# A change to a kernel

A Trainium2 kernel in Tile. Each change is traced through the code before it is run; then its result is given, and at the end why.

## The inputs

From the reference program:

~~~python
D_MODEL = 1024
BATCH = 1
SEQ = 256
DEPTH = 2
GRID_W = 64
CTX_LEN = 256
EPS = 1e-6
CONV_WIDTH = 512
CONV_K = 3
DA_HEADS = 4
DA_HEAD_DIM = 64
DA_V_DIM = 2 * DA_HEAD_DIM
DA_WIDTH = DA_HEADS * DA_V_DIM
EVEN_IN = 3 * CONV_WIDTH + 3 * DA_WIDTH
EVEN_MIX = CONV_WIDTH + DA_WIDTH
Q_BLOCK = 128
ROPE_BASE = 10000.0
LRU_WIDTH = 1024
LRU_BLOCKS = 8
LRU_BLOCK = LRU_WIDTH // LRU_BLOCKS
LRU_CONV_K = 4
LRU_C = 8.0
N_GROUPS = 4
EXPERTS_PER_GROUP = 4
N_EXPERTS = N_GROUPS * EXPERTS_PER_GROUP
D_EXPERT = 512
TOP_K = 2
N_EVEN = (DEPTH + 1) // 2
N_ODD = DEPTH // 2
kernel_name = "hybrid_conv_diffattn_rglru_hmoe_dit"
~~~

The reference program's inputs, by name, type and shape:

~~~text
x: float32 [1, 256, 1024]
c: float32 [1, 1024]
ctx: float32 [1, 256, 1024]
c_ctx: float32 [1024]
ada_w: float32 [2, 1024, 6144]
ada_b: float32 [2, 6144]
norm_mix: float32 [2, 1024]
norm_ffn: float32 [2, 1024]
ev_w_in: float32 [1, 1024, 3072]
ev_conv_w: float32 [1, 3, 512]
ev_conv_b: float32 [1, 512]
ev_q_norm: float32 [1, 64]
ev_k_norm: float32 [1, 64]
ev_lam_q1: float32 [1, 64]
ev_lam_k1: float32 [1, 64]
ev_lam_q2: float32 [1, 64]
ev_lam_k2: float32 [1, 64]
ev_sub_norm: float32 [1, 128]
ev_w_out: float32 [1, 1024, 1024]
od_w_in: float32 [1, 1024, 2048]
od_conv_w: float32 [1, 2, 4, 1024]
od_conv_b: float32 [1, 2, 1024]
od_w_a: float32 [1, 2, 8, 128, 128]
od_b_a: float32 [1, 2, 1024]
od_w_x: float32 [1, 2, 8, 128, 128]
od_b_x: float32 [1, 2, 1024]
od_lam: float32 [1, 2, 1024]
od_w_out: float32 [1, 1024, 1024]
moe_w_grp: float32 [2, 1024, 4]
moe_b_grp: float32 [2, 4]
moe_w_rt: float32 [2, 1024, 4, 4]
moe_b_rt: float32 [2, 4, 4]
moe_w_gate: float32 [2, 16, 1024, 512]
moe_w_up: float32 [2, 16, 1024, 512]
moe_w_down: float32 [2, 16, 512, 1024]
~~~

## The kernel

This version passes the check below. Parts that the changes do not touch are left out, as marked.

~~~python
import math
from collections import deque
from contextlib import ExitStack, nullcontext
import concourse.bass as bass
import concourse.tile as tile
from concourse import mybir
from concourse._compat import with_exitstack
F = mybir.dt.float32
R = mybir.dt.float32r
BF = mybir.dt.bfloat16
I32 = mybir.dt.int32
AF = mybir.ActivationFunctionType
ALU = mybir.AluOpType
AX = mybir.AxisListType.X
D = 1024
KD = 8
NT = 4
NU = 23
NP = 7
EPS = 1e-6
NE = 16
NL = 2
CAP0 = 128
CAP1 = 64
BIG = 4096
SPILL0 = 4
SPILL1 = 3
HEADS = 4
HD = 64
LAM0 = 0.8 - 0.6 * math.exp(-0.3 * 0)
@with_exitstack
def backbone(ctx: ExitStack, tc: tile.TileContext, a: dict, out: bass.AP):
    nc = tc.nc
    V, S, G, T = nc.vector, nc.scalar, nc.gpsimd, nc.tensor
    cst = ctx.enter_context(tc.tile_pool(name="cst", bufs=1))
    ps = ctx.enter_context(tc.tile_pool(name="ps", bufs=1, space=bass.MemoryType.PSUM))
    dr = ctx.enter_context(tc.tile_pool(name="dr", bufs=1, space=bass.MemoryType.DRAM))
    def view(t, shape, dt=F):
        n = math.prod(shape[1:])
        if dt != F:
            t = t.bitcast(dt)
        t = t[0:shape[0], 0:n]
        if len(shape) > 2:
            names = "abcd"[:len(shape) - 1]
            t = t.rearrange(f"p ({' '.join(names)}) -> p {' '.join(names)}", **dict(zip(names[1:], shape[2:])))
        return t
    class Ring:
        def __init__(self, pool, name, n, m):
            self.tiles = [pool.tile([128, m], F, name=f"{name}{i}") for i in range(n)]
            self.i = -1
            self.kept = set()
        def next(self, shape, dt=F):
            self.i = (self.i + 1) % len(self.tiles)
            while self.i in self.kept:
                self.i = (self.i + 1) % len(self.tiles)
            return view(self.tiles[self.i], shape, dt)
    zs_ring = Ring(ps, "bz", 4, 512)
    as_ring = Ring(ps, "ba", 4, 512)
    units = deque(range(NU))
    held = {}
    piece_turn = [0]
    def bank(shape, tag="a"):
        return (zs_ring if tag == "z" else as_ring).next(shape)
    def place(tag, n, shape, name, dt):
        m = n * 4 // mybir.dt.size(dt)
        return view(cst.tile([128, m], dt, name=name, tag=tag, bufs=1), shape)
    spare = []
    def piece(shape, name, dt=F):
        if spare:
            spare.append(spare.pop(0))
            return view(spare[-1], shape, dt)
        piece_turn[0] = (piece_turn[0] + 1) % NP
        return place(f"piece{piece_turn[0]}", 512, shape, name, dt)
    def unit(shape, name, dt=F, newest=False):
        i = units.pop() if newest else units.popleft()
        t = place(f"unit{i}", 2048, shape, name, dt)
        held[id(t)] = (t, i)
        return t
    def give(*vs):
        for v in vs:
            units.append(held.pop(id(v))[1])
    smalls = {}
    def small(shape, name, dt=F):
        key = (name, tuple(shape))
        if key not in smalls:
            smalls[key] = cst.tile(shape, dt, name=f"{name}_{len(smalls)}")
        return smalls[key]
# ... lines 88 to 90 left out
    def load_ahead(n=None):
        if n is not None:
            ahead[0] = n
        while todo and todo[0] and len(loaded) < ahead[0] and units:
            key, shape, src = todo.popleft()
            w = unit(shape, "w")
            nc.sync.dma_start(w, src)
            loaded.append((key, w))
    def resume(n):
        assert todo.popleft() is None
        load_ahead(n)
    def wtile(key):
        if not loaded:
            load_ahead(1)
        k, w = loaded.popleft()
        assert k == key, (k, key)
        load_ahead()
        return w
    def used(*ws):
        give(*ws)
        load_ahead()
    turn = [0]
    def lo_engine():
        turn[0] += 1
        return G if turn[0] % 6 == 0 else V
    def split(hi, lo, src, eng=None, first=None):
        if first is None:
            S.activation(hi, src, AF.Copy)
        else:
            first.tensor_copy(hi, src)
        (eng or lo_engine()).tensor_sub(lo, src, hi.bitcast(F))
    def parts_of_w(newest=False):
        return [unit([128, 2, 2, 512], "wsp", R, newest) for _ in range(2)]
    def split_w(w, eng=None, first=None, p=None):
        p = p or parts_of_w()
        for i in range(2):
            split(p[i][:, 0], p[i][:, 1], w[:, 2 * i:2 * i + 2], eng[i] if isinstance(eng, tuple) else eng, first)
        used(w)
        return p
    def chunk(p, k):
        return [p[k // 2][:, i, k % 2] for i in range(2)]
    final = [None]
    def mm3(o, l, r, start, stop):
        T.matmul(o, l[0], r[0], start=start, stop=False)
        T.matmul(o, l[0], r[1], start=False, stop=False)
        final[0] = T.matmul(o, l[1], r[0], start=False, stop=stop)
    def part(t, k):
        return [h[k // 4][:, k % 4] for h in t]
    def tokens_by(actT, key, nb):
        o = [bank([128, 512], "z") for _ in range(nb)]
        for k0 in range(0, KD, 4):
            p = split_w(wtile((*key, k0)))
            for kk in range(4):
                k = k0 + kk
                at = part(actT, k)
                for b in range(nb):
                    mm3(o[b], [t[:, b * 128:(b + 1) * 128] for t in at], chunk(p, kk), k == 0, k == KD - 1)
                if kk % 2:
                    used(p[kk // 2])
        return o
    def split_cols(w, m, eng=None):
        p = unit([128, 2, KD, 128], "wsp", R)
        for k0 in (0, 4):
            split(p[:, 0, k0:k0 + 4], p[:, 1, k0:k0 + 4], w[:, k0:k0 + 4, m * 128:(m + 1) * 128], eng)
        return p
    def rows_by(actT, key, cols, between=lambda: None):
        w = wtile(key)
        o = None
        for m in range(2):
            p = split_cols(w, m)
            if m == 1:
                used(w)
            if m * cols % 512 == 0:
                o = bank([128, 512], "z")
            r = o[:, m * cols % 512:m * cols % 512 + cols]
            for k in range(KD):
                mm3(r, [p[:, i, k] for i in range(2)], [t[:, 0:cols] for t in part(actT, k)], k == 0, k == KD - 1)
                if k == 3:
                    between()
            used(p)
            between()
            yield r
    evict_turn = [0]
    def evict(dst, src):
        evict_turn[0] += 1
        if evict_turn[0] % 2:
            S.activation(dst, src, AF.Copy)
        else:
            V.tensor_copy(dst, src)
    pi = piece([128, 128], "pi", I32)
    G.iota(pi, pattern=[[1, 128]], base=0, channel_multiplier=-1)
    ident = cst.tile([128, 128], F, name="ident")
    V.tensor_scalar(ident, pi, 0.0, None, op0=ALU.is_equal)
    before = cst.tile([128, 128], BF, name="before")
    V.tensor_scalar(before, pi, 0.0, None, op0=ALU.is_gt)
    ones_bf = cst.tile([128, 128], BF, name="ones_bf")
    V.memset(ones_bf, 1.0)
    slot0 = cst.tile([128, 128], F, name="slot0")
    G.iota(slot0, pattern=[[1, 128]], base=0, channel_multiplier=0, allow_small_or_imprecise_dtypes=True)
    slot1 = cst.tile([128, 2, 64], F, name="slot1")
    def set_slot1():
        G.iota(slot1, pattern=[[BIG, 2], [1, 64]], base=0, channel_multiplier=0, allow_small_or_imprecise_dtypes=True)
    set_slot1()
    fld = cst.tile([128, 2, NT, 3], F, name="fld")
    tok = cst.tile([128, NT], F, name="tok")
# ... lines 196 to 200 left out
    def load_x(s):
        n = ("x", "ctx")[s]
        xt[s] = unit([128, 2, D], "x" + n)
        nc.sync.dma_start(xt[s], a[n].rearrange("o (b p) d -> p (o b) d", p=128))
    def xb(b):
        return xt[b // 2][:, b % 2]
    cT = cst.tile([128, KD, 2], F, name="cT")
    nc.sync.dma_start(cT, a["cT"])
    normT = cst.tile([128, 2, KD], F, name="normT")
    nc.sync.dma_start(normT, a["normT"])
    def w_ada(l, g, ks=range(KD)):
        todo.extend((("ada", l, g, k), [128, 2048], a["ada_w"][l, k * 128:(k + 1) * 128, g * 2048:(g + 1) * 2048])
                    for k in ks)
    def w_half(key, src):
        todo.extend(((*key, k0), [128, 4, 512], src[:, k0:k0 + 4]) for k0 in (0, 4))
    def w_rows(key, src):
        todo.append((key, [128, KD, 256], src))
    def w_first(l, es):
        for n in ("wg", "wu"):
            for k0 in (0, 4):
                todo.extend(((n, l, e, k0), [128, 4, 512], a[n][l, e][:, k0:k0 + 4]) for e in es)
    def w_second(l, es):
        for h in range(2):
            todo.extend((("wd", l, e, h), [128, 4, 512], a["wd"][l, e, h]) for e in es)
    w_ada(0, 0)
    for t, n in enumerate("qkv"):
# ... lines 227 to 259 left out
    def constants():
        r = {}
        def load(n, shape, src, t=None):
            r[n] = cst.tile(shape, F, name=n) if t is None else view(t, shape)
            nc.sync.dma_start(r[n], src)
        def rows(n, m):
            return bass.AP(tensor=a[n].tensor, offset=a[n].offset, ap=[[0, 128], [1, m]])
        t = unit([128, 8, 256], "ev")
        q = t[:, 4]
# ... lines 269 to 278 left out
    sT = cst.tile([128, KD, 32], F, name="sT")
# ... lines 280 to 282 left out
    AT, BT = [[cst.tile([128, 2, KD], F, name=f"{n}{l}") for l in range(2)] for n in ("AT", "BT")]
    vectors = [None]
    def ada(l, g, late=False):
# ... lines 286 to 288 left out
        def biases():
            r = piece([128, 512], "vectors")
            V.memset(r, 0.0)
            for s in range(2):
                G.dma_start(r[s::32], a["ada_b"][l, g * 2048:(g + 1) * 2048].rearrange("(j c) -> j c", j=4))
            if g != 2:
                return r, None
            gains = piece([64, 512], "gains")
            V.memset(gains, 0.0)
            for s in range(2):
                G.dma_start(gains[s::32], a["norm_ffn"][l].rearrange("(j c) -> j c", j=2))
            return r, gains
        for k in range(KD):
# ... lines 302 to 304 left out
            for j in range(4):
                T.matmul(m[32 * j:32 * j + 32], sT[:, k], w[:, j * 512:(j + 1) * 512],
                         start=(k == 0), stop=(k == KD - 1), tile_position=(0, 32 * j))
            used(w)
            if k < KD - 1:
                yield
# ... lines 311 to 315 left out
        if g:
# ... lines 317 to 323 left out
            rows[l, g] = dr.tile([2, 4, 512], F, name=f"rows{l}{g}")
# ... lines 325 to 327 left out
    def run(steps):
        for _ in steps:
            pass
    def mixer_scales(l):
        p = bank([128, 4, 128])
        for c in range(4):
            T.transpose(p[:, c], vectors[0][:, c * 128:(c + 1) * 128], ident)
        A = cst.tile([128, 2, KD], F, name=f"A{l}")
        B = cst.tile([128, 2, KD], F, name=f"B{l}")
        for s in range(2):
            for h in range(2):
                V.tensor_copy(B[:, s, 4 * h:4 * h + 4], p[:, :, 32 * h + s])
                V.scalar_tensor_tensor(A[:, s, 4 * h:4 * h + 4], p[:, :, 64 + 32 * h + s], 1.0,
                                       normT[:, l, 4 * h:4 * h + 4], op0=ALU.add, op1=ALU.mult)
        scales[l] = A, B
    def row_tile(t, l, v, s):
        src = rows[l, v // 2][s, 2 * (v % 2):2 * (v % 2) + 2]
        nc.sync.dma_start(t, bass.AP(tensor=src.tensor, offset=src.offset, ap=[[0, 128], [1, D]]))
    def gate_rows(l, v, ns):
        t = unit([128, 2, D], "gates")
        for s in range(ns):
            row_tile(t[:, s], l, v, s)
        return t
    cl = cst.tile([128, 2, KD, 4], F, name="cl")
    warmed = small([128, 1], "warmed")
    def warm(f, after):
        with tc.issue_after(after.ins):
            S.activation(warmed, ident[:, 0:1], f)
    def rsqrt(dst, ss, n, shape, tag="", tmp=None):
        v, y, t = tmp or [small(shape, "rs_" + i + tag) for i in "vyt"]
        V.tensor_scalar(v, ss, 1.0 / n, EPS, op0=ALU.mult, op1=ALU.add)
        sqrt = S.activation(y, v, AF.Sqrt)
        V.reciprocal(y, y)
        V.tensor_mul(t, y, y)
        V.tensor_mul(t, t, v)
        V.tensor_scalar(t, t, -0.5, 1.5, op0=ALU.mult, op1=ALU.add)
        V.tensor_mul(dst, y, t)
        return sqrt
    def normed(s, ss):
        for b in (2 * s, 2 * s + 1):
            S.activation(piece([128, D], "sq", BF), xb(b), AF.Square, accum_out=ss[:, b:b + 1])
        r = small([128, 2], f"rstd{s}")
        rsqrt(r, ss[:, 2 * s:2 * s + 2], float(D), [128, 2], f"x{s}")
        xn = unit([128, 2, D], "xn")
        for b in range(2):
            V.tensor_scalar(xn[:, b], xb(2 * s + b), r[:, b:b + 1], None, op0=ALU.mult)
        return xn
    def pair_T(xn, k):
        p = bank([128, 2, 256])
        for i in range(2):
            for b in range(2):
                T.transpose(p[:, i, b * 128:(b + 1) * 128], xn[:, b, (k + i) * 128:(k + i + 1) * 128], ident)
        return p
    def first_norm():
        ss = small([128, NT], "ss")
        xT = []
        for s in range(2):
            xn = normed(s, ss)
            give(xt[s])
            xT.append(unit([128, KD, 256], "xT"))
            for k in range(0, KD, 2):
                evict(xT[s][:, k:k + 2], pair_T(xn, k))
            give(xn)
        return xT
    def first_T(xT):
        tiles = [[unit([128, 4, 512], "hT", R) for _ in range(2)] for _ in range(2)]
        hT = [[[t[:, :, s * 256:(s + 1) * 256] for t in h] for h in tiles] for s in range(2)]
        A, B = scales[0]
# ... lines 396 to 407 left out
    def second_T(ready):
# ... lines 409 to 412 left out
        for s in range(2):
# ... lines 414 to 417 left out
            for k in range(0, KD, 2):
                p = pair_T(xn, k)
                h = piece([128, 2, 256], "hk") if s else whole[:, k:k + 2]
                A, B = [[t[:, s, k + i:k + i + 1] for i in range(2)] for t in scales[1]]
# ... lines 422 to 426 left out
    def add_gated(b, h, y, g):
        hs = slice(h * 512, (h + 1) * 512)
        t = piece([128, 512], "gy")
        V.tensor_mul(t, y, g[:, hs])
        V.tensor_add(xb(b)[:, hs], xb(b)[:, hs], t)
    def out_proj(mixT, key, nb, gates, then):
        for h in range(2):
            ws = [split_w(wtile((key, h, k0))) for k0 in (0, 4)]
            for b in range(nb):
                y = bank([128, 512], "z")
                for k in range(KD):
                    mm3(y, [t[:, b * 128:(b + 1) * 128] for t in part(mixT, k)],
                        chunk(ws[k // 4], k % 4), k == 0, k == KD - 1)
                add_gated(b, h, y, gates[:, b // 2])
                if h and b:
                    then(b - 1)
            used(*ws[0], *ws[1])
        then(nb - 1)
    def even_mixer(xT):
        load_ahead(5)
        hT = first_T(xT)
        cg, sg = [view(consts["ev"][:, 2 + i], [128, 2, 2, HD]) for i in range(2)]
        for t in range(2):
            gb = qkg[:, t:t + 1, :].to_broadcast([128, 2, HD])
# ... lines 451 to 453 left out
        def heads(t, banks):
            raw = unit([128, NT, 512], "raw")
            ss, r, *tmp = [view(consts["ev"][:, 5], [128, 5, NT, 8])[:, i] for i in range(5)]
            for b, p in enumerate(banks):
                S.activation(raw[:, b], p, AF.Copy)
# ... lines 459 to 477 left out
        def headsT(raw):
            tT = [unit([128, HEADS, 512], "qT", R) for _ in range(2)]
            for h in range(HEADS):
                p = bank([128, 512])
                for b in range(NT):
                    T.transpose(p[:, b * 128:(b + 1) * 128], raw[:, b, h * 128:(h + 1) * 128], ident)
                split(tT[0][:, h], tT[1][:, h], p, V)
            give(raw)
            return tT
# ... lines 487 to 489 left out
        lam = small([128, 4], "lam")
        pr = piece([128, HD], "lpr")
        for i in range(2):
            V.scalar_tensor_tensor(pr, lamv[:, 2 * i], 1.0, lamv[:, 2 * i + 1], op0=ALU.mult, op1=ALU.mult,
                                   accum_out=lam[:, i:i + 1])
        with tc.issue_after(exps[0].ins):
# ... lines 496 to 504 left out
        for b, p in enumerate(tokens_by(hT, ("v",), NT)):
            evict(v[:, b], p)
        kT = headsT(kraw)
        outa = unit([128, 4, 512], "outa")
        ob = unit([128, NT, 512], "ob")
        def scores(h, b):
# ... lines 511 to 515 left out
            for m in range(2):
                mm3(sp[m][:, 0:nk], [t[64 * m:64 * m + 64, h, b * 128:(b + 1) * 128] for t in qT],
                    [t[64 * m:64 * m + 64, h, k0:512] for t in kT], True, True)
            for m in range(2):
# ... lines 520 to 528 left out
        def values(st):
            h, b, nk, e, mx, (p, o) = st
            k0 = 512 - nk
            for c in range(nk // 128):
                T.transpose(p[:, c * 128:(c + 1) * 128], e[:, c * 128:(c + 1) * 128], ident)
            wT = piece([128, 512], "wT")
            S.activation(wT[:, 0:nk], p[:, 0:nk], AF.Copy)
            for c in range(nk // 128):
                T.matmul(o[:, 0:128], wT[:, c * 128:(c + 1) * 128], v[:, k0 // 128 + c, h * 128:(h + 1) * 128],
                         start=(c == 0), stop=(c == nk // 128 - 1))
            V.tensor_scalar(ob[:, b, h * 128:(h + 1) * 128], o[:, 0:128], mx[:, 6:7], None, op0=ALU.mult)
        def attention():
            st = None
            for h in range(HEADS):
                for b in range(NT):
                    nx = scores(h, b)
                    if st is not None:
                        values(st)
                    st = nx
                    yield
            values(st)
            yield
        run(ada(1, 1))
        att = attention()
        it = (o for i in range(6) for o in rows_by(hT, ("conv", i), 512, lambda: next(att, None)))
        for m in range(4):
            o = next(it)
# ... lines 556 to 596 left out
    def moe_rows(l, ns):
        AB = []
        for s in range(ns):
            t = unit([128, 2, D], "AB")
            row_tile(t[:, 0], l, 4, s)
            row_tile(t[:, 1], l, 3, s)
            AB.append(t)
        return AB
    def router(l, ns):
# ... lines 606 to 613 left out
            T.matmul(p[:, s], ident[0:2, s:s + 1].to_broadcast([2, 128]), both, start=True, stop=True)
            V.tensor_add(rc[:, s], p[:, s], br[:, l])
        for s in range(ns):
            V.tensor_mul(wa[s], wr, AT[l][:, s, :, None].to_broadcast([128, KD, 20]))
        return wa, rc
    def moe_norm(nb, tag, AB, parts, each=lambda b, h: None):
        wa, rc = parts
        h2, ts, last = [], [], []
        lg = small([128, nb, 20], "lg")
        ss = small([128, NT], "ss2")
        def logits(b):
            xT = []
            for c0 in (0, 4):
                p = bank([128, 4, 128], tag)
                for c in range(4):
                    T.transpose(p[:, c], xb(b)[:, (c0 + c) * 128:(c0 + c + 1) * 128], ident)
                xT.append(piece([128, 4, 128], "x2T"))
                evict(xT[-1], p)
            lp = bank([128, 20], tag)
            for c in range(KD):
                T.matmul(lp, xT[c // 4][:, c % 4], wa[b // 2][:, c], start=(c == 0), stop=(c == KD - 1))
            S.activation(piece([128, D], "sq", BF), xb(b), AF.Square, accum_out=ss[:, b:b + 1])
            r = small([128, 1], f"rstd{b}")
            rsqrt(r, ss[:, b:b + 1], float(D), [128, 1], f"m{b}")
            V.scalar_tensor_tensor(lg[:, b], lp, r, rc[:, b // 2], op0=ALU.mult, op1=ALU.add)
            return r
        def norm(b, r):
            if b % 2 == 0:
                ts.append(unit([128, 2, D], "h2"))
            h = ts[b // 2][:, b % 2]
            for i in range(2):
                c = slice(512 * i, 512 * i + 512)
                V.scalar_tensor_tensor(h[:, c], xb(b)[:, c], r, AB[b // 2][:, 0, c], op0=ALU.mult, op1=ALU.mult)
                (G if i else V).tensor_add(h[:, c], h[:, c], AB[b // 2][:, 1, c])
            h2.append(h)
            each(b, h)
        def step(b):
            r = logits(b)
            if b < nb - 1:
                norm(b, r)
            else:
                last.append(r)
        def rest():
            norm(nb - 1, last[0])
            give(*AB)
        return step, h2, ts, lg, rest
    def first_max(e, nb, oh, f, tag):
        m = small([128, nb], "fm_m" + tag)
        V.tensor_reduce(m, e, axis=AX, op=ALU.max)
        V.tensor_tensor(oh, e, m[:, :, None].to_broadcast([128, nb, 4]), op=ALU.is_lt)
        io4 = slot0[:, None, 0:4].to_broadcast([128, nb, 4])
        V.scalar_tensor_tensor(oh, oh, 64.0, io4, op0=ALU.mult, op1=ALU.add)
        V.tensor_reduce(f, oh, axis=AX, op=ALU.min)
        V.tensor_tensor(oh, io4, f[:, :, None].to_broadcast([128, nb, 4]), op=ALU.is_equal)
        return m
    def route(nb, lg, cap):
        goh = small([128, nb, 4], "goh")
        gf = small([128, nb], "gf")
        gm = first_max(lg[:, :, 0:4], nb, goh, gf, "g")
        gx = small([128, nb, 4], "gx")
        V.tensor_tensor(gx, lg[:, :, 0:4], gm[:, :, None].to_broadcast([128, nb, 4]), op=ALU.subtract)
        S.activation(gx, gx, AF.Exp)
        psel = small([128, nb], "psel")
        V.tensor_reduce(psel, gx, axis=AX, op=ALU.add)
        V.reciprocal(psel, psel)
        es = small([128, nb, 4], "es")
        et = piece([128, nb, 4, 4], "et")
        V.tensor_mul(et, lg[:, :, 4:20].rearrange("p b (g e) -> p b e g", g=4),
                     goh[:, :, None, :].to_broadcast([128, nb, 4, 4]))
        V.tensor_reduce(es, et, axis=AX, op=ALU.add)
        eoh = small([128, 2, nb, 4], "eoh")
        ef = small([128, 2, nb], "ef")
        m1 = first_max(es, nb, eoh[:, 0], ef[:, 0], "a")
        e2 = small([128, nb, 4], "e2")
        V.scalar_tensor_tensor(e2, eoh[:, 0], -1e30, es, op0=ALU.mult, op1=ALU.add)
        m2 = first_max(e2, nb, eoh[:, 1], ef[:, 1], "b")
        oh = piece([128, 2, nb, 16], "oh")
        for i in range(2):
            V.tensor_mul(oh[:, i].rearrange("p b (g e) -> p b g e", g=4),
                         goh[:, :, :, None].to_broadcast([128, nb, 4, 4]),
                         eoh[:, i, :, None, :].to_broadcast([128, nb, 4, 4]))
        Mb = small([128, nb, 16], "Mb", BF)
        V.tensor_add(Mb, oh[:, 0], oh[:, 1])
        pp = bank([128, nb + 1, 16])
        for b in range(nb + 1):
            for c in range(min(b + 1, nb)):
                T.matmul(pp[:, b], before if c == b else ones_bf, Mb[:, c], start=(c == 0), stop=(c == min(b, nb - 1)))
        pos = small([128, 2, nb], "pos")
        tmp = piece([128, 2, nb, 16], "rtmp")
        V.tensor_mul(tmp, oh, pp[:, None, 0:nb].to_broadcast([128, 2, nb, 16]))
        V.tensor_reduce(pos, tmp, axis=AX, op=ALU.add)
        w = small([128, 2, nb], "wsel")
        d = small([128, nb], "wd")
        V.tensor_sub(d, m2, m1)
        warm(AF.Silu, S.activation(d, d, AF.Exp))
        dn = small([128, nb], "wdn")
        V.tensor_scalar(dn, d, 1.0, None, op0=ALU.add)
        V.reciprocal(dn, dn)
        V.tensor_mul(w[:, 0], dn, psel)
        V.tensor_mul(w[:, 1], w[:, 0], d)
        key = small([128, 2, nb], "key")
        V.scalar_tensor_tensor(key, gf[:, None].to_broadcast([128, 2, nb]), 4.0, ef, op0=ALU.mult, op1=ALU.add)
        V.scalar_tensor_tensor(key, key, float(BIG), pos, op0=ALU.mult, op1=ALU.add)
        mc = small([128, 1], "mc")
        V.tensor_reduce(mc, pp[:, nb], axis=AX, op=ALU.max)
        over = small([128, 4], "over")
        V.tensor_scalar(over, slot0[:, 0:4], 128.0, float(cap), op0=ALU.mult, op1=ALU.add)
        V.tensor_scalar(over, over, mc, None, op0=ALU.is_lt)
        nr = small([128, 1], "nr")
        V.tensor_reduce(nr, over, axis=AX, op=ALU.add)
        nri = small([128, 1], "nri", I32)
        V.tensor_copy(nri, nr)
        return oh, pos, key, w, nri
    def put_parts(dst, p):
        if isinstance(dst, tuple):
            S.activation(dst[0], p, AF.Copy)
            V.tensor_sub(dst[1], p, dst[0].bitcast(F))
        else:
            evict(dst, p)
    def sliced(dst, c):
        return tuple(d[:, c] for d in dst) if isinstance(dst, tuple) else dst[:, c]
    def transposed(dst, src, nk):
        n = min(nk, 4)
        for c0 in range(0, nk, n):
            p = bank([128, n, 128])
            for c in range(n):
                T.transpose(p[:, c], src[:, (c0 + c) * 128:(c0 + c + 1) * 128], ident)
            put_parts(sliced(dst, slice(c0, c0 + n)), p)
        return dst
    def slots_by(actT, srcs, nk, done=used):
        o = bank([128, 512])
        n = 128 // len(srcs)
        for k0 in range(0, nk, 4):
            ws = [get(k0) for get in srcs]
            for k in range(4):
                for i, w in enumerate(ws):
                    T.matmul(o[i * n:(i + 1) * n], actT[:, k0 + k, i * n:(i + 1) * n], w[:, k],
                             start=(k0 + k == 0), stop=(k0 + k == nk - 1))
            done(*ws)
        return o
    silu = [None]
    def act_of(gp, up, gate=None):
        s = piece([128, 512], "silu")
        silu[0] = S.activation(s, gp, AF.Silu)
        t = piece([128, 512], "act")
        if gate is None:
            V.tensor_mul(t, up, s)
        else:
            V.scalar_tensor_tensor(t, up, gate, s, op0=ALU.mult, op1=ALU.mult)
        return t
    def down(t, y, srcs, done=used, then=lambda h: None):
        actT = transposed(piece([128, 4, 128], "actT"), t, 4)
        for h in range(2):
            evict(y[:, h * 512:(h + 1) * 512], slots_by(actT, [s[h] for s in srcs], 4, done))
            then(h)
    def wget(n, l, e):
        return lambda k0: wtile((n, l, e, k0))
    def dget(l, e):
        return [lambda k0, h=h: wtile(("wd", l, e, h)) for h in range(2)]
    def slots_of(key, w, nb, target, off):
        if nb == 2:
            both = piece([128, 2, nb, 128], "S")
            Sl, Sw = both[:, 0], both[:, 1]
        else:
            Sl, Sw = [piece([128, nb, 128], "S") for _ in range(2)]
        ts = piece([128, 4, 128], "St")
        for b in range(nb):
            t = ts[:, b]
            V.tensor_scalar(Sl[:, b], target, key[:, 0, b:b + 1], off, op0=ALU.subtract, op1=ALU.is_equal)
            V.tensor_scalar(t, target, key[:, 1, b:b + 1], off, op0=ALU.subtract, op1=ALU.is_equal)
            V.tensor_scalar(Sw[:, b], Sl[:, b], w[:, 0, b:b + 1], None, op0=ALU.mult)
            V.scalar_tensor_tensor(Sw[:, b], t, w[:, 1, b:b + 1], Sw[:, b], op0=ALU.mult, op1=ALU.add)
            V.tensor_add(Sl[:, b], Sl[:, b], t)
        return Sl, Sw
    def gather_slots(hgT, h2, Sl):
        for c0 in range(0, KD, 4):
            p = bank([128, 4, 128])
            for c in range(4):
                k = c0 + c
                for b, h in enumerate(h2):
                    T.matmul(p[:, c], h[:, k * 128:(k + 1) * 128], Sl[:, b], start=(b == 0), stop=(b == len(h2) - 1))
            put_parts(sliced(hgT, slice(c0, c0 + 4)), p)
    def spill_rounds(l, cap, nb, load, key, w, nri, empty=lambda zeros: None):
        n = nc.values_load(nri[0:1, 0:1], min_val=0, max_val=4, skip_runtime_bounds_check_because="a sum of four compares")
        def keep(*ws):
            pass
        with tc.If(n > 0):
            h2, more = load()
            gates = gate_rows(l, 5, nb // 2)
            buf = unit([128, 4, 512], "buf")
            hy = unit([128, 2, D], "hy")
            hgT, y = hy[:, 0].rearrange("p (k n) -> p k n", k=KD), hy[:, 1]
            places = [unit([128, 4, 512], "places") for _ in range(2)]
            spare.extend(t[:, i] for t in places for i in range(4))
            V.memset(y, 0.0)
            empty(y)
            cur = slot1.rearrange("p a b -> p (a b)")
            V.tensor_scalar(cur, slot0, float(cap), None, op0=ALU.add)
            with tc.For_i(0, n, 1):
                with tc.For_i(0, NE, 1) as e:
                    def dyn(src):
                        def get(k0):
                            nc.sync.dma_start(buf, src.rearrange("o p k f -> (o p) k f")[:, k0:k0 + 4])
                            return buf
                        return get
                    Sl, Sw = slots_of(key, w, nb, cur, 0.0)
                    gather_slots(hgT, h2, Sl)
                    t = act_of(*[slots_by(hgT, [dyn(a[m][l, bass.ds(e, 1)])], KD, keep) for m in ("wg", "wu")])
                    down(t, y, [[dyn(a["wd"][l, bass.ds(e, 1), h]) for h in range(2)]], keep)
                    SwT = transposed(hgT[:, 0:nb], Sw.rearrange("p b n -> p (b n)"), nb)
                    for b in range(nb):
                        for h in range(2):
                            o = bank([128, 512])
                            T.matmul(o, SwT[:, b], y[:, h * 512:(h + 1) * 512], start=True, stop=True)
                            add_gated(b, h, o, gates[:, b // 2])
                    V.tensor_scalar(cur, cur, float(BIG), None, op0=ALU.add)
                V.tensor_scalar(cur, cur, 128.0 - NE * BIG, None, op0=ALU.add)
            set_slot1()
            spare.clear()
            give(gates, buf, hy, *places, *more)
    def moe0(h2, ts, lg, rest, h2d):
        load_ahead(13)
        hg = unit([128, 2, D], "hg")
        G.memset(hg, 0.0)
        rest()
        oh, pos, key, w, nri = route(NT, lg, CAP0)
        V.tensor_copy(fld[:, :, :, 2], w)
        nc.sync.dma_start(wr, a["wr"][:, 1])
        of = piece([128, 2 * NT, NE, 3], "of")
        V.tensor_mul(of, oh.rearrange("p i b e -> p (i b) e")[:, :, :, None].to_broadcast([128, 2 * NT, NE, 3]),
                     fld.rearrange("p i b f -> p (i b) f")[:, :, None, :].to_broadcast([128, 2 * NT, NE, 3]))
        tp = bank([128, NE, 3])
        for i in range(2):
            at = piece([128, NT, 128], "at")
            for b in range(NT):
                V.tensor_scalar(at[:, b], slot0, pos[:, i, b:b + 1], None, op0=ALU.is_equal)
                T.matmul(tp.rearrange("p e f -> p (e f)"), at[:, b], of[:, i * NT + b].rearrange("p e f -> p (e f)"),
                         start=(i + b == 0), stop=(i == 1 and b == NT - 1))
        tid = small([128, NE, 2], "tid", I32)
        V.tensor_scalar(tid, tp[:, :, 0:2], float(BIG), None, op0=ALU.add)
        last = small([128, NL, NT], "last")
        for j in range(NL):
            V.tensor_scalar(last[:, j], slot0[:, 0:NT], -128.0, float(BIG), op0=ALU.mult, op1=ALU.add)
            V.tensor_scalar(last[:, j], last[:, j], tp[:, NE - NL + j, 0:1], None, op0=ALU.add)
        tg = small([128, NE], "tg")
        V.tensor_copy(tg, tp[:, :, 2])
        z = dr.tile([2 * NT * 128, D], F, name="z")
        ys = unit([128, 2, D], "ys")
        G.memset(ys[:, 1], 0.0)
        puts = []
        def scatter(rows, src):
            st = G.indirect_dma_start(
                out=z, out_offset=bass.IndirectOffsetOnAxis(ap=rows, axis=0),
                in_=src, in_offset=None, bounds_check=2 * NT * 128 - 1, oob_is_err=False)
            for q in puts:
                tc.declare_no_dep(st.ins, q.ins, reason="rows of other choices")
            puts.append(st)
        def put(e, i):
            scatter(tid[:, e, 1:2], ys[:, i])
        def empty(zeros):
            row = small([128, 2, NT], "row")
            V.tensor_scalar(row, pos, float(CAP0), float(BIG), op0=ALU.is_lt, op1=ALU.mult)
            V.tensor_add(row, row, fld[:, :, :, 1])
            rowi = small([128, 2, NT], "rowi", I32)
            V.tensor_scalar(rowi, row, float(BIG), None, op0=ALU.add)
            for i in range(2):
                for b in range(NT):
                    scatter(rowi[:, i, b:b + 1], zeros)
        def again():
            t = [unit([128, 2, D], "h2") for _ in range(2)]
            for b in range(NT):
                nc.sync.dma_start(t[b // 2][:, b % 2], h2d[b * 128:(b + 1) * 128])
            return [t[b // 2][:, b % 2] for b in range(NT)], t
        def fetch(e):
            G.indirect_dma_start(out=hg[:, e % 2], out_offset=None, in_=h2d,
                                 in_offset=bass.IndirectOffsetOnAxis(ap=tid[:, e, 0:1], axis=0),
                                 bounds_check=NT * 128 - 1, oob_is_err=False)
        own = piece([128, NT, 128], "own")
        for b in range(NT):
            V.tensor_scalar(own[:, b], slot0, key[:, 0, b:b + 1], None, op0=ALU.is_equal)
            V.scalar_tensor_tensor(own[:, b], slot0, key[:, 1, b:b + 1], own[:, b], op0=ALU.is_equal, op1=ALU.add)
        def first(e):
            hgT = unit([128, 2, KD, 128], "hgT", R)
            parts = (hgT[:, 0], hgT[:, 1])
            if e == 0:
                gather_slots(parts, h2, own)
                give(*ts)
            else:
                transposed(parts, hg[:, e % 2], KD)
            hT = [[hgT[:, i, 0:4], hgT[:, i, 4:8]] for i in range(2)]
            o = [tokens_by(hT, (n, 0, e), 1)[0] for n in ("wg", "wu")]
            give(hgT)
            return act_of(*o, tg[:, e:e + 1])
        def second(e, t):
            at = (piece([128, 4, 128], "actT", R), piece([128, 4, 128], "actT", R))
            transposed(at, t, 4)
            for h in range(2):
                p = split_w(wtile(("wd", 0, e, h)))
                o = bank([128, 512])
                for k in range(4):
                    mm3(o, [a[:, k] for a in at], chunk(p, k), k == 0, k == 3)
                    if k % 2:
                        used(p[k // 2])
                hs = slice(h * 512, (h + 1) * 512)
                if e < NE - NL:
                    evict(ys[:, e % 2, hs], o)
                else:
                    y = yl[e - NE + NL]
                    put_parts((y[:, 0, hs], y[:, 1, hs]), o)
        for j in range(NL):
            put(NE - NL + j, 1)
        for e in range(1, 3):
            fetch(e)
        t = first(0)
        load_ahead(12)
        yl = []
        for e in range(NE):
            t2 = first(e + 1) if e + 1 < NE else None
            if e < NE - 3:
                fetch(e + 3)
            second(e, t)
            t = t2
            if e < NE - NL:
                put(e, e % 2)
            if e == SPILL0 - 1:
                load_ahead(8)
            if e == SPILL0:
                spill_rounds(0, CAP0, NT, again, key, w, nri, empty)
                load_ahead(12)
            if e == NE - NL - 1:
                yl = [unit([128, 2, D], "yl", R) for _ in range(NL)]
        warm(AF.Sqrt, silu[0])
        give(hg, ys)
        gates = gate_rows(0, 5, 2)
        own = unit([128, NL, NT, 128], "own", R)
        for j in range(NL):
            for b in range(NT):
                V.tensor_scalar(own[:, j, b], slot0, last[:, j, b:b + 1], None, op0=ALU.is_equal)
        zt = z.rearrange("(i b p) d -> i b p d", i=2, p=128)
        for b in range(NT):
            zb = unit([128, 2, D], "zb")
            for i in range(2):
                nc.sync.dma_start(zb[:, i], zt[i, b])
            G.tensor_add(zb[:, 0], zb[:, 0], zb[:, 1])
            V.tensor_mul(zb[:, 0], zb[:, 0], gates[:, b // 2])
            V.tensor_add(xb(b), xb(b), zb[:, 0])
            give(zb)
        resume(1)
        def ready(s):
            for b in (2 * s, 2 * s + 1):
                for h in range(2):
                    p = bank([128, 512], "az"[s])
                    for n in range(2 * NL):
                        T.matmul(p, own[:, n // 2, b], yl[n // 2][:, n % 2, h * 512:(h + 1) * 512],
                                 start=(n == 0), stop=(n == 2 * NL - 1))
                    add_gated(b, h, p, gates[:, s])
            if s == 1:
                give(gates, own, *yl)
        return ready
    def moe1(h2, ts, lg, rest):
        nb = 2
        load_ahead(13)
        oh, pos, key, w, nri = route(nb, lg, CAP1)
        rest()
        ys = unit([128, 2, D], "ys")
        hgTs = unit([128, 2, D], "hgT")
        hgTs = hgTs.rearrange("p i (k n) -> p i k n", k=KD)
        SwTs = view(ys[:, 1], [128, 2, nb, 128])
        acc = [[bank([128, 512], "z") for _ in range(2)] for _ in range(nb)]
        def first(pr):
            e = 2 * pr
            Sl, Sw = slots_of(key, w, nb, slot1.rearrange("p a b -> p (a b)"), -float(e * BIG))
            hgT = hgTs[:, pr % 2]
            gather_slots(hgT, h2, Sl)
            SwT = transposed(SwTs[:, pr % 2], Sw.rearrange("p b n -> p (b n)"), nb)
            return SwT, act_of(*[slots_by(hgT, [wget(n, 1, e + i) for i in range(2)], KD) for n in ("wg", "wu")])
        def second(pr, st):
            e = 2 * pr
            SwT, t = st
            y = ys[:, 0]
            def add(h):
                hs = slice(h * 512, (h + 1) * 512)
                for b in range(nb):
                    T.matmul(acc[b][h], SwT[:, b], y[:, hs], start=(pr == 0), stop=(pr == 7))
                if pr == 7:
                    for b in range(nb):
                        add_gated(b, h, acc[b][h], gates[:, 0])
                        nc.sync.dma_start(out[0, b * 128:(b + 1) * 128, hs], xb(b)[:, hs])
            down(t, y, [dget(1, e + i) for i in range(2)], then=add)
        st = first(0)
        for pr in range(NE // 2):
            st2 = first(pr + 1) if pr < 7 else None
            if pr == 7:
                gates = gate_rows(1, 5, 1)
            second(pr, st)
            st = st2
            if pr == SPILL1 - 1:
                load_ahead(8)
            if pr == SPILL1:
                spill_rounds(1, CAP1, nb, lambda: (h2, []), key, w, nri)
                load_ahead(13)
    def decay_rates(after):
        lam = ocw[:, :, :, 7]
        t0, t1, t2, t3 = (cl[:, :, :, i] for i in range(4))
        V.tensor_scalar(t0, lam, -1.0, 0.0, op0=ALU.mult, op1=ALU.max)
        V.tensor_scalar(t1, lam, 0.0, 2.0, op0=ALU.min, op1=ALU.mult)
        V.tensor_sub(t1, t1, lam)
        with tc.issue_after(after.ins):
            S.activation(t1, t1, AF.Exp)
        V.tensor_scalar(t2, t1, 2.0, None, op0=ALU.add)
        t4 = small([128, 2, KD], "sp4")
        V.tensor_copy(t4, t2)
        V.reciprocal(t4, t4)
        V.tensor_mul(t1, t1, t4)
        V.tensor_mul(t2, t1, t1)
        V.memset(t3, 1.0 / 19.0)
        for n in range(17, 0, -2):
            V.tensor_mul(t3, t3, t2)
            V.tensor_scalar(t3, t3, 1.0 / n, None, op0=ALU.add)
        V.tensor_mul(t3, t3, t1)
        V.scalar_tensor_tensor(t0, t3, 2.0, t0, op0=ALU.mult, op1=ALU.add)
        V.tensor_scalar(t1, t0, -8.0, None, op0=ALU.mult)
        V.tensor_scalar(t2, t0, 8.0, None, op0=ALU.mult)
        V.tensor_scalar(t3, t0, -16.0, None, op0=ALU.mult)
    def odd_mixer(ready):
        w = wtile(("u", 0))
        wz = [split_cols(w, m, G) for m in range(2)]
        give(w)
        load_ahead(5)
        tiles, hT, whole = second_T(ready)
        load_ahead(2)
        wax = []
        items = [(way, d) for way in range(2) for d in range(2)]
        us, st = {}, {}
        last = []
        def table(*args, **kw):
            with tc.issue_after(last.pop().ins) if last else nullcontext():
                last.append(S.activation(*args, **kw))
        def z(i, between=lambda: None):
            if i % 2 == 0:
                us[i // 2] = unit([128, 2, 2, 2, 256], "u")
            u = us[i // 2][:, i % 2]
            if i == 0:
                ps = wz
            else:
                w = wtile(("u", i))
                ps = [split_cols(w, m) for m in range(2)]
                used(w)
            o = [bank([128, 2, 256], "z") for _ in range(2)]
            for m, s in ((0, 0), (1, 0), (0, 1), (1, 1)) if i == 0 else ((0, 0), (0, 1), (1, 0), (1, 1)):
                for k in range(KD):
                    mm3(o[m][:, s], [ps[m][:, n, k] for n in range(2)], part(hT[s], k), k == 0, k == KD - 1)
                between()
                if s == 1:
                    used(ps[m])
                    V.tensor_copy(u[:, m, 1], o[m][:, 0])
                    S.activation(u[:, m, 0], o[m][:, 1], AF.Copy)
        def conv(i):
            uc = unit([128, 4, 512], "uc")
            for n, (way, d) in enumerate(items):
                f = 2 * i + d
                c = uc[:, n].rearrange("p (s n) -> p s n", s=2)
                src = us[i // 2][:, i % 2, d]
                if way:
                    src = src[:, :, ::-1]
                for j in range(4):
                    tap = ocw[:, way, f, (j if way else 3 - j):(j if way else 3 - j) + 1]
                    if j == 0:
                        G.tensor_scalar(c, src, tap, ocw[:, way, f, 4:5], op0=ALU.mult, op1=ALU.add)
                    else:
                        V.scalar_tensor_tensor(c[:, :, j:256], src[:, :, 0:256 - j], tap, c[:, :, j:256],
                                               op0=ALU.mult, op1=ALU.add)
            if i % 2:
                give(us[i // 2])
            st[i] = [uc]
        def gate(i):
            uc = st[i][0]
            rr = unit([128, 4, 512], "rr")
            st[i].append(rr)
            for n, (way, d) in enumerate(items):
                f = 2 * i + d
                ii = piece([128, 512], "ii")
                for g, (dst, bi) in enumerate(((rr[:, n], 5), (ii, 6))):
                    p = bank([128, 512])
                    T.matmul(p, wax[g][:, way, f], uc[:, n], start=True, stop=True)
                    table(dst, p, AF.Sigmoid, bias=ocw[:, way, f, bi:bi + 1])
                G.tensor_mul(uc[:, n], uc[:, n], ii)
        def factors(pair):
            for i in pair:
                st[i].append(unit([128, 4, 512], "b"))
        def sums(f, i):
            return st[f // 4 * 2][2][:, f % 4, 256 * i:256 * i + 256]
        def scan(pair):
            each = [(i, n, way, 2 * i + d) for i in pair for n, (way, d) in enumerate(items)]
            for i, n, way, f in each:
                uc, rr, b = st[i]
                table(b[:, n], rr[:, n], AF.Tanh, scale=cl[:, way, f, 2:3])
            yield
            for i, n, way, f in each:
                uc, rr, b = st[i]
                e2 = piece([128, 512], "e2")
                if n % 2:
                    table(e2, rr[:, n], AF.Exp, scale=cl[:, way, f, 3:4])
                table(rr[:, n], rr[:, n], AF.Exp, scale=cl[:, way, f, 1:2])
                if n % 2 == 0:
                    G.tensor_mul(e2, rr[:, n], rr[:, n])
                V.scalar_tensor_tensor(b[:, n], e2, 1.0, b[:, n], op0=ALU.add, op1=ALU.mult)
            yield
            for i, n, way, f in each:
                b = st[i][2]
                table(b[:, n], b[:, n], AF.Sqrt)
            yield
            h0 = {}
            for i, n, way, f in each:
                uc, rr, b = st[i]
                V.tensor_mul(uc[:, n], uc[:, n], b[:, n])
                h = piece([128, 512], "hs")
                V.tensor_tensor_scan(h, rr[:, n], uc[:, n], 0.0, op0=ALU.mult, op1=ALU.add)
                if way == 0:
                    h0[f] = h
                else:
                    V.tensor_add(sums(f, 0), h0[f][:, 256:512], h[:, 256:512][:, ::-1])
            for i in pair:
                give(*st[i][0:2])
            give(st[pair[1]][2])
        ys = []
        def yrows(i):
            w = wtile(("y", i))
            o = bank([128, 2, 256], "z")
            for m in range(2):
                for k in range(KD):
                    T.matmul(o[:, m], w[:, k, m * 128:(m + 1) * 128], whole[:, k], start=(k == 0), stop=(k == KD - 1))
                ys.append(o[:, m])
            used(w)
        def gelu(fs):
            for f in fs:
                table(sums(f, 1), ys[f], AF.Gelu_apprx_tanh)
        z(0)
        wax.extend(wtile(("wax", i)) for i in range(2))
# ... lines 1153 to 1161 left out
        for _ in range(3):
# ... lines 1163 to 1180 left out
        def mix(fs):
            gelu(fs)
            for d in fs:
                V.tensor_mul(sums(d, 1), sums(d, 1), sums(d, 0))
                split(*part(mixT, d), sums(d, 1))
        def outs(k0, order, wps):
            ws = [split_w(wtile(("od_out", h, k0)), first=None if k0 else V, eng=(G, V) if k0 else G, p=p)
                  for h, p in enumerate(wps)]
            for h, b in order:
                for k in range(k0, k0 + 4):
                    mm3(y[b][h], [t[:, b * 128:(b + 1) * 128] for t in part(mixT, k)],
                        chunk(ws[h], k % 4), k == 0, k == KD - 1)
            give(*ws[0], *ws[1])
        steps = scan((2, 3))
        for _ in range(2):
# ... lines 1196 to 1206 left out
        AB = moe_rows(1, 1), router(1, 1)
# ... lines 1208 to 1231 left out
    AB = moe_rows(0, 2), router(0, 2)
    h2d = dr.tile([NT * 128, D], F, name="h2d")
    step, *tokens = moe_norm(NT, "a", *AB, lambda b, h: nc.sync.dma_start(h2d[b * 128:(b + 1) * 128], h))
    out_proj(mixT, "ev_out", NT, g1, step)
    give(*mixT[0], *mixT[1], g1)
    ready = moe0(*tokens, h2d)
    moe1(*odd_mixer(ready))
_OUTS = [((1, 256, 1024), "float32")]
def _layout(i):
    import numpy as np
    def kp(w):
        *lead, n, f = w.shape
        w = w.reshape(*lead, n // 128, 128, f)
        return np.swapaxes(w, -3, -2)
    def halves(w):
        w = kp(w)
        return np.moveaxis(w.reshape(*w.shape[:-1], 2, 512), -2, -4)
    def vec(v):
        v = v.reshape(*v.shape[:-1], v.shape[-1] // 128, 128)
        return np.moveaxis(v, -1, 0)
# ... lines 1252 to 1266 left out
    return {
# ... lines 1268 to 1283 left out
        "od_w_out": halves(i["od_w_out"][0]),
        "wg": kp(i["moe_w_gate"]), "wu": kp(i["moe_w_up"]), "wd": halves(i["moe_w_down"]),
    }
def kernel(**inputs):
# ... lines 1288 to 1294 left out
    for name, v in _layout({k: _np.asarray(v) for k, v in inputs.items()}).items():
        v = _np.ascontiguousarray(v)
        arrays[f"in_{name}_dram"] = v
        args[name] = nc.dram_tensor(f"in_{name}_dram", v.shape, _mybir.dt.from_np(v.dtype), kind="ExternalInput").ap()
    shape, dtype = _OUTS[0]
    out = nc.dram_tensor("out_0_dram", shape, _mybir.dt.from_np(_np.dtype(dtype)), kind="ExternalOutput").ap()
# ... lines 1301 to 1305 left out
~~~

## The check

Each version is built for the chip and then run in the instruction-level simulator with its race detector on. The run must end, and the outputs must be finite and agree with the reference within bounds. A version can fail by a data race, a semaphore race, a deadlock, NaN or inf, wrong values, a read of memory that it has not written, or a refusal by the build. The simulator fills memory that was never written with NaN and refuses most reads of bytes that still belong to an earlier tile. Tile gives a tile its slot at its first write; tiles of one tag take their slots in the order in which the code first writes them, while other ready work may be reordered; a deadlock over slots is found when the kernel is built.

## Change 1, to the kernel above

~~~diff
--- before.py
+++ after.py
@@ -761,11 +761,10 @@
         else:
             V.scalar_tensor_tensor(t, up, gate, s, op0=ALU.mult, op1=ALU.mult)
         return t
-    def down(t, y, srcs, done=used, then=lambda h: None):
+    def down(t, put, srcs, done=used):
         actT = transposed(piece([128, 4, 128], "actT"), t, 4)
         for h in range(2):
-            evict(y[:, h * 512:(h + 1) * 512], slots_by(actT, [s[h] for s in srcs], 4, done))
-            then(h)
+            put(h, slots_by(actT, [s[h] for s in srcs], 4, done))
     def wget(n, l, e):
         return lambda k0: wtile((n, l, e, k0))
     def dget(l, e):
@@ -819,7 +818,7 @@
                     Sl, Sw = slots_of(key, w, nb, cur, 0.0)
                     gather_slots(hgT, h2, Sl)
                     t = act_of(*[slots_by(hgT, [dyn(a[m][l, bass.ds(e, 1)])], KD, keep) for m in ("wg", "wu")])
-                    down(t, y, [[dyn(a["wd"][l, bass.ds(e, 1), h]) for h in range(2)]], keep)
+                    down(t, lambda h, o: evict(y[:, h * 512:(h + 1) * 512], o), [[dyn(a["wd"][l, bass.ds(e, 1), h]) for h in range(2)]], keep)
                     SwT = transposed(hgT[:, 0:nb], Sw.rearrange("p b n -> p (b n)"), nb)
                     for b in range(nb):
                         for h in range(2):
@@ -975,31 +974,32 @@
         load_ahead(13)
         oh, pos, key, w, nri = route(nb, lg, CAP1)
         rest()
-        ys = unit([128, 2, D], "ys")
+        ys = unit([128, 2, D], "ys", R)
         hgTs = unit([128, 2, D], "hgT")
         hgTs = hgTs.rearrange("p i (k n) -> p i k n", k=KD)
-        SwTs = view(ys[:, 1], [128, 2, nb, 128])
+        SwTs = ys.rearrange("p i (j b n) -> p i j b n", j=4, b=nb)
         acc = [[bank([128, 512], "z") for _ in range(2)] for _ in range(nb)]
         def first(pr):
             e = 2 * pr
             Sl, Sw = slots_of(key, w, nb, slot1.rearrange("p a b -> p (a b)"), -float(e * BIG))
             hgT = hgTs[:, pr % 2]
             gather_slots(hgT, h2, Sl)
-            SwT = transposed(SwTs[:, pr % 2], Sw.rearrange("p b n -> p (b n)"), nb)
+            SwT = transposed((SwTs[:, 0, pr % 2], SwTs[:, 1, pr % 2]), Sw.rearrange("p b n -> p (b n)"), nb)
             return SwT, act_of(*[slots_by(hgT, [wget(n, 1, e + i) for i in range(2)], KD) for n in ("wg", "wu")])
         def second(pr, st):
             e = 2 * pr
             SwT, t = st
-            y = ys[:, 0]
-            def add(h):
-                hs = slice(h * 512, (h + 1) * 512)
+            def add(h, o):
+                y = [piece([128, 512], "y", R) for _ in range(2)]
+                put_parts(tuple(y), o)
                 for b in range(nb):
-                    T.matmul(acc[b][h], SwT[:, b], y[:, hs], start=(pr == 0), stop=(pr == 7))
+                    mm3(acc[b][h], [t[:, b] for t in SwT], y, pr == 0, pr == 7)
                 if pr == 7:
+                    hs = slice(h * 512, (h + 1) * 512)
                     for b in range(nb):
                         add_gated(b, h, acc[b][h], gates[:, 0])
                         nc.sync.dma_start(out[0, b * 128:(b + 1) * 128, hs], xb(b)[:, hs])
-            down(t, y, [dget(1, e + i) for i in range(2)], then=add)
+            down(t, add, [dget(1, e + i) for i in range(2)])
         st = first(0)
         for pr in range(NE // 2):
             st2 = first(pr + 1) if pr < 7 else None
~~~

### Trace

1. The diff, hunk by hunk.
 - `down(t, put, srcs, done=used)`: the write into `y` and the `then` callback become a single `put(h, o)`, where `o` is an "a" bank.
 - `spill_rounds`: the call passes a lambda that evicts into `y[:, h * 512:(h + 1) * 512]`.
 - `moe1` set-up: `ys` becomes float32r, and `SwTs` becomes a [128, 2, 4, 2, 128] view of the whole unit.
 - `first`: `SwT` becomes a tuple of a high and a low part, at `SwTs[:, 0, pr % 2]` and `SwTs[:, 1, pr % 2]`.
 - `second`/`add`: `y` becomes two `piece([128, 512], "y", R)` tiles per half, filled by `put_parts`. The accumulating matmul becomes `mm3`. `hs` moves under `pr == 7`.

2. The spill lambda. `hy[:, 1]` is bound to `y` before the lambda is made, and the lambda runs at once inside `down`. It writes the same columns with the same `evict` from the same bank as the old line. The later read `T.matmul(o, SwT[:, b], y[:, ...])` still sees it. Nothing changes there.

3. Shape of `SwTs`. `ys` is [128, 2, 1024], and 1024 = j 4 × b 2 × n 128. `SwTs[:, 0, pr % 2]` is [128, 2, 128], at words 0-255 or 256-511 of row 0, and the low part has the same offsets in row 1. `transposed` with nk = 2 gives n = 2, and `sliced` takes `d[:, 0:2]` of each part. The bank view p is [128, 2, 128], so the shapes agree. Pairs 0 and 1 use disjoint words, and no `y` is kept in `ys` any longer, so nothing overlaps.

4. Operand legality. `put_parts` writes high by `S.activation(dst[0], p, AF.Copy)` and low by `V.tensor_sub(dst[1], p, dst[0].bitcast(F))`, with one PSUM input and one SBUF input. The Trainium skill allows VectorE at most one tensor input from PSUM, which is met. `mm3` takes `[t[:, b] for t in SwT]` and `y`, all float32r, 128 by 128 against 128 by 512: one bank of output. The comprehension's `t` does not disturb the outer `t`.

5. Accumulation flags. `mm3(acc[b][h], ..., pr == 0, pr == 7)` gives start only on the first of three matmuls at pr = 0 and stop only on the third at pr = 7. Each of the four `acc` tiles is a whole "z" bank of its own, so no other group's start clears its bits. With the Trainium skill's rule that a `first_mm` clears its whole bank × quadrants, these groups stay apart.

6. Piece slots. `piece_turn[0] = (piece_turn[0] + 1) % NP` with NP = 7 and `bufs=1` per tag: allocation k and allocation k + 7 share a slot. Question: does every piece see its last read before the code writes the seventh later one?
 Number the allocations from `first(0)`:
 - first(0): S 1, St 2, silu 3, act 4 (this is t for pair 0).
 - pr = 0, first(1): S 5, St 6, silu 7, act 8 (t for pair 1).
 - second(0): actT 9, reading t at 4; y high and low for h = 0: 10, 11; for h = 1: 12, 13. Allocation 11 reuses the slot of 4, whose read by the transposes is already in the code. actT 9 is last read at h = 1, before 16. These are sound.
 - pr = 1, first(2): S 14 (slot of 7, silu already read), St 15, silu 16, act 17.
 - second(1): actT 18, whose transposes read t at 8.
 Allocation 15 has the tag of allocation 8, yet 8 is read only in second(1), after first(2) has been written out.

7. Cross-check with the old code: five pieces per pair, S, St, silu, act, actT. From an act the next are actT +1, S +2, St +3, silu +4, act +5, actT +6, and the read comes there. The largest distance is 6, just under NP = 7. With four more in each `second`, the read comes at distance 10. The constant fitted the old code exactly.

8. Can reordering save it? St 15 takes its slot at its first write, `V.tensor_scalar(t, target, key[:, 1, b:b + 1], ...)` in `slots_of`. That write waits for the release of act 8, which needs every access of act 8, including `T.transpose(p[:, c], src[...], ident)` in second(1). Question: could those transposes run early, before anything that needs St 15?
 Their target is an "a" bank from a ring of four. In first(2) the banks go: gather c0 = 0 at i, gather c0 = 4 at i+1, SwT at i+2, wg at i+3, wu at i+4 = i. The actT transposes take i+5 = i+1, the bank of the second gather. They must wait for that gather's `evict`, which waits for its matmuls, which read `Sl[:, b]`. `Sl` is finished by `V.tensor_add(Sl[:, b], Sl[:, b], t)`, where t is St 15.
 The cycle is: St 15 write → release of act 8 → transposes of act 8 → bank i+1 drained → gather matmuls → Sl → St 15 write. Every edge is a data or slot dependency, so no order of ready work breaks it.

9. Does `spare` divert these pieces? `spare.extend` happens only inside `spill_rounds`, which is first called after second(3) because SPILL1 = 3, and `spare.clear()` ends it. At pr = 1 `spare` is empty (the moe0 call cleared it too), so the ring is the one counted.

10. The last trip: at pr = 7 `add_gated` takes `gy` pieces after the y pieces; actT sees two y and two gy before the h = 1 read, a distance of 4. That is harmless, and it comes later than the fault.

11. Weighing. Layout, flags, dtypes and the spill path all close. The slot cycle at pr = 1, between `St` of pair 2 and `act` of pair 1, holds on every schedule and is met while slots are given out, before any value is computed. The forecast is a deadlock over the piece slots, found when the kernel is built.

Verdict before the run: it deadlocks (chance of passing: 3 in 100).

### Result

The version deadlocked.

~~~text
DeadlockException: Deadlock detected!
Tile St_6895 (needed by I-6897, InstTensorScalarPtr from kernel.py::782) is waiting for a slot of tag 'piece3' of pool 'cst' (bufs=1); all of that tag's slots are held by act_6842.
Tile w_6964 (needed by I-6965, InstDMACopy from kernel.py::97) is waiting for a slot of tag 'unit11' of pool 'cst' (bufs=1); all of that tag's slots are held by w_6744.
Tile w_6966 (needed by I-6967, InstDMACopy from kernel.py::97) is waiting for a slot of tag 'unit3' of pool 'cst' (bufs=1); all of that tag's slots are held by w_6792.
Tile w_6986 (needed by I-6987, InstDMACopy from kernel.py::97) is waiting for a slot of tag 'unit21' of pool 'cst' (bufs=1); all of that tag's slots are held by w_6794.
Tile w_6988 (needed by I-6989, InstDMACopy from kernel.py::97) is waiting for a slot of tag 'unit5' of pool 'cst' (bufs=1); all of that tag's slots are held by w_6804.
Tile w_7008 (needed by I-7009, InstDMACopy from kernel.py::97) is waiting for a slot of tag 'unit2' of pool 'cst' (bufs=1); all of that tag's slots are held by w_6806.
Tile w_7010 (needed by I-7011, InstDMACopy from kernel.py::97) is waiting for a slot of tag 'unit8' of pool 'cst' (bufs=1); all of that tag's slots are held by w_6816.
Tile w_7064 (needed by I-7065, InstDMACopy from kernel.py::97) is waiting for a slot of tag 'unit19' of pool 'cst' (bufs=1); all of that tag's slots are held by w_6818.
Tile w_7066 (needed by I-7067, InstDMACopy from kernel.py::97) is waiting for a slot of tag 'unit16' of pool 'cst' (bufs=1); all of that tag's slots are held by w_6828.
Tile w_7100 (needed by I-7101, InstDMACopy from kernel.py::97) is waiting for a slot of tag 'unit17' of pool 'cst' (bufs=1); all of that tag's slot
  line 1301, in kernel: with _tile.TileContext(nc) as tc:
~~~

## Trying a fix

Step 8 of the trace found this fault, on the counts of steps 6 and 7: St_6895, needed by I-6897, is pair 2's `St`, and act_6842, holding piece3, is pair 1's `act`. The `y` pieces must leave that ring; half of each `ys` row is free.

~~~diff
--- before.py
+++ after.py
@@ -991,5 +991,5 @@
             SwT, t = st
             def add(h, o):
-                y = [piece([128, 512], "y", R) for _ in range(2)]
+                y = [ys[:, i, 512:1024] for i in range(2)]
                 put_parts(tuple(y), o)
                 for b in range(nb):
~~~

Each pair again takes five pieces, so an `act` is read at distance 6, under NP = 7. `SwTs` uses words 0-511 of each `ys` row and `y` words 512-1023, so nothing overlaps and no unit is added. The second half's write must wait for the first half's six matmuls, an ordinary dependency in program order. The remaining risk is a fault in the float32r path that the deadlock hid; it weighs little, since moe0 uses the same pattern. Chance of passing: 91 in 100.

The patched version passed the check.

The run confirms that the slot cycle is gone and that values pass; the patched version was not run on a chip. It cures the fault, giving up separate `y` storage for the two halves, so their overlap. Two counts are too wide: "Each pair again takes five pieces" leaves out the last pair's four `gy`, and distance 6 is the largest: pair 0's `act` has 5, pair 7's has 2.

## Why change 1 failed

The deciding rule is in `piece`: with `% NP`, NP = 7 and `bufs=1`, a tile's last read must not depend on the write of the seventh later piece. Before the change `y` lay in `ys[:, 0]`, outside that ring, and `down` took only `actT` from it. That kept the largest distance at 6, with one tag to spare.

On a chip. The build stops while the instructions are being ordered, so no program exists and nothing reaches a chip.

The trace in hindsight. Steps 6 to 8 decided it. Step 6's collision of 15 with 8, step 7's largest distances of 6 before and 10 after, and step 8's bank i+1 all recount correctly. Step 7's last sentence, that the constant fitted the old code exactly, is false for this loop: the sixth later piece is `actT`, whose write follows the transposes that read `act`, so six tags would have held these pieces too.

Step 8 asked whether reordering could free `act` early and concluded that it cannot; the deadlock bears that out. The patched version keeps the `put_parts`, `mm3` and start/stop flags of steps 4 and 5 and step 3's `SwTs` layout, so all three steps hold in the simulator. Step 3's remark that no `y` is kept in `ys` no longer applies, but `SwTs` uses j 0 and 1 alone, so words 512-1023 of each row were free. Step 8's bank count takes `kept` of the "a" ring to be empty in `moe1`; no printed line adds to it, and any line that does is left out.

To carry over. When a change takes more tiles from a rotating set of single-buffer tags inside a software-pipelined loop, recount the allocations between each tile's first write and its last read in the next trip. If that reaches the number of tags, check whether the last read depends on the tile that wants the slot.
